# A change to a kernel

A Trainium2 kernel in raw Bass. Each change is traced through the code before it is run; then its result is given, and at the end why.

## The inputs

From the reference program:

~~~python
D_MODEL = 1024
BATCH = 1
SEQ = 256
DEPTH = 2
PLE_DIM = 256
NORM_EPS = 1e-6
N_EVEN = (DEPTH + 1) // 2
N_ODD = DEPTH // 2
CHUNK = 64
MIX_WIDTH = D_MODEL
GLA_HEADS = 4
GLA_DV = MIX_WIDTH // (2 * GLA_HEADS)
GLA_DK = GLA_DV // 2
GLA_GATE_RANK = 16
GLA_GATE_NORM = 16.0
RET_HEADS = 4
RET_DV = MIX_WIDTH // (2 * RET_HEADS)
RET_DK = RET_DV // 2
ROPE_BASE = 10000.0
EVEN_SPLIT_SIZES = (GLA_HEADS * GLA_DK, GLA_HEADS * GLA_DK, GLA_HEADS * GLA_DV, GLA_HEADS * GLA_DV, GLA_GATE_RANK, RET_HEADS * RET_DK, RET_HEADS * RET_DK, RET_HEADS * RET_DV, RET_HEADS * RET_DV)
EVEN_PROJ = sum(EVEN_SPLIT_SIZES)
POOL_WINDOWS = (2, 4, 8, 16)
POOL_GROUPS = 4
POOL_WIDTH = MIX_WIDTH // 2
POOL_GROUP_WIDTH = POOL_WIDTH // POOL_GROUPS
S5_H = 16
S5_P = 64
S5_WIDTH = MIX_WIDTH - POOL_WIDTH
S5_GROUPS = S5_WIDTH // S5_H
DT_MIN = 1e-3
DT_MAX = 1e-1
PEER_HEADS = 8
PEER_NKEYS = 128
PEER_EXPERTS = PEER_NKEYS * PEER_NKEYS
PEER_TOPK = 16
PEER_DKEY = 256
PEER_BLOCK = 128
~~~

The reference program's inputs, by name, type and shape:

~~~text
x: float32 [1, 256, 1024]
p: float32 [2, 1, 256, 256]
positions: int32 [256]
norm_mix_w: float32 [2, 1024]
norm_ffn_w: float32 [2, 1024]
norm_ple_w: float32 [2, 1024]
final_norm_w: float32 [1024]
ev_w_in: float32 [1, 1024, 3088]
ev_gla_w_up: float32 [1, 16, 256]
ev_gla_b_up: float32 [1, 256]
ev_gla_norm_w: float32 [1, 128]
ev_ret_norm_w: float32 [1, 512]
ev_w_out: float32 [1, 1024, 1024]
od_w_in: float32 [1, 1024, 1024]
od_pool_w: float32 [1, 4, 128, 128]
od_pool_scale: float32 [1, 512]
od_s5_a_re: float32 [1, 32, 64]
od_s5_a_im: float32 [1, 32, 64]
od_s5_log_dt: float32 [1, 32]
od_s5_b_re: float32 [1, 32, 64, 16]
od_s5_b_im: float32 [1, 32, 64, 16]
od_s5_c_re: float32 [1, 32, 16, 64]
od_s5_c_im: float32 [1, 32, 16, 64]
od_s5_d: float32 [1, 32, 16]
od_s5_w_glu: float32 [1, 512, 512]
od_s5_b_glu: float32 [1, 512]
od_w_out: float32 [1, 1024, 1024]
peer_w_q: float32 [2, 1024, 2048]
peer_sub_keys: float32 [2, 8, 2, 128, 128]
peer_u: float32 [2, 16384, 1024]
peer_v: float32 [2, 16384, 1024]
ple_w_proj: float32 [2, 256, 1024]
ple_w_gate: float32 [2, 1024, 1024]
~~~

## The kernel

This version passes the check below. Parts that the changes do not touch are left out, as marked.

~~~python
from contextlib import ExitStack
import numpy as np
import concourse.bass as bass
from concourse import mybir
ALU = mybir.AluOpType
ACT = mybir.ActivationFunctionType
F32 = mybir.dt.float32
F32R = mybir.dt.float32r
I32 = mybir.dt.int32
U32 = mybir.dt.uint32
AX_X = mybir.AxisListType.X
P = 128
SEQ = 256
NB = SEQ // P
D = 1024
DC = D // P
DEPTH = 2
EPS = 1e-6
CHUNK = 64
HEADS = 8
HD = 64
PAIRS = HEADS // 2
GATE_RANK = 16
GATE_NORM = 16.0
NKEYS = 128
TOPK = 16
PH = 8
HP = 2 * PH
PLE = 256
S5_TILES = 16
AHEAD = 40
NG = SEQ // 4
PLE_FROM = 48
ODD_FROM = 98
WINDOWS = (2, 4, 8, 16)
TWO_PI = 2.0 * np.pi
ROUND = 1.5 * 2.0 ** 23
# ... lines 38 to 40 left out
PI_LOW = 3.1415925
LOWEST = -3.4e38
OUTPUTS = []
def plan_outputs():
    def add(taker, *names):
        OUTPUTS.extend((n, taker) for n in names)
    def transposed(site):
        add("dve", *[f"xnT{site}.{i}" for i in range(4)])
    def peer(layer):
        add("act", *[f"q{layer}.{i}" for i in range(8)])
        add("act", *[f"scores{layer}.{i}" for i in range(8)])
        add("act", *[f"routes{layer}.{i}" for i in range(2)])
    def ple(layer):
        add("act", *[f"gate{layer}.{i}" for i in range(4)])
        add("dve", *[f"ple{layer}.{i}" for i in range(4)])
# ... lines 56 to 65 left out
    add("dve", *[f"mix0.{i}" for i in range(4)])
    transposed(1)
    peer(0)
    transposed(2)
    ple(0)
    transposed(3)
    add("act", "ucT.0", "ucT.1", "udT.0", "udT.1")
    add("act", "pmT.0", "pmT.1")
    for half in range(2):
        add("dve", *[f"bu.{8 * half + j}" for j in range(8)])
        add("dve", f"ys.{half}")
    add("act", "glu.0", "glu.1")
    add("dve", *[f"mix1.{i}" for i in range(4)])
    transposed(4)
    peer(1)
    transposed(5)
    ple(1)
plan_outputs()
NUMBER = {name: n for n, (name, _) in enumerate(OUTPUTS)}
RANK = {name: sum(t == taker for _, t in OUTPUTS[:n]) for n, (name, taker) in enumerate(OUTPUTS)}
CONST = {}
def constants():
# ... lines 88 to 90 left out
    i = np.arange(CHUNK)
    scale = HD ** -0.5
    diff = i[None, None, :] - j[:, None, None]
    retmask = np.where(diff >= 0, np.exp(lg[None, :, None] * np.maximum(diff, 0)), 0.0) * scale
# ... lines 95 to 101 left out
    parts = [
        ("ident", np.eye(P)), ("iota", np.tile(p, (P, 1))), ("iota16", np.tile(p[:16], (P, 1))),
        ("gend", gend), ("kdec", kdec), ("freq", np.tile(freq, (P, 1))),
        ("retmask", retmask.reshape(P, -1)), ("qdec", qdec.reshape(P, -1)), ("starts", np.tile(starts, (P, 1))),
        ("time", np.tile(t, (P, 1))),
# ... lines 107 to 112 left out
    return (np.concatenate([a for _, a in parts], axis=1).astype(np.float32),
            np.tile(count.reshape(1, -1), (P, 1)).astype(np.float32))
NCONST = constants()[0].shape[1]
COL = {}
# ... lines 117 to 120 left out
NCOL = sum(w for _, w in COL.values())
SITES = ("mix0", "ffn0", "ple0", "mix1", "ffn1", "ple1")
def program(nc, consts, counts, cols, rows, pos, x, pT, w_even, w_ra, w_up, w_out0, w_odd, w_pool, s5_b, s5_c,
            w_glu, w_out1, w_q, keys, u_tab, v_tab, w_ple, out):
    with ExitStack() as ctx:
        def sb(name, shape, dt=F32):
            return ctx.enter_context(nc.sbuf_tensor(name, shape, dt))
        def sem(name):
            return ctx.enter_context(nc.semaphore(name))
        banks = [ctx.enter_context(nc.psum_tensor(f"bank{i}", [P, 512], F32)) for i in range(8)]
        big = sb("big", [P, 32768])
# ... lines 132 to 134 left out
        xnT = sb("xnT", [P, DC, SEQ])
# ... lines 136 to 140 left out
        def C(name):
            a, b = CONST[name]
            return cst[:, a:b]
        def K(name, i=0, n=None):
            a, w = COL[name]
            return col[:, a + i:a + (i + n if n else w)]
        def region(base, a, n):
            return base[:, a:a + n]
# ... lines 149 to 157 left out
        s_wout = sem("w_out_loaded")
# ... lines 159 to 164 left out
        s_late = sem("glu_pool_loaded")
        s_raw = [sem(f"table_slot_loaded{i}") for i in range(4)]
        s_out = sem("out_stored")
        pe_out = sem("pe_output")
        taken = {"act": sem("act_took"), "dve": sem("dve_took")}
        v_step = sem("dve_step")
# ... lines 171 to 219 left out
        s_sin = sem("s5_sin_ready")
        s_c = sem("s5_c_ready")
        s_pool = sem("pooled_ready")
# ... lines 223 to 228 left out
        def done(eng, ins, s):
            count[s] = count.get(s, 0) + 1
            ins.then_inc(s, 1)
            eng.wait_ge(s, count[s])
        def took(eng, ins, who):
            done(eng, ins, taken[who])
        def output(pe, name):
            n = NUMBER[name]
            if n >= 8:
                before, taker = OUTPUTS[n - 8]
                pe.wait_ge(taken[taker], RANK[before] + 1)
            return banks[n % 8]
        def arrive(eng, name):
            eng.wait_ge(pe_out, NUMBER[name] + 1)
            return banks[NUMBER[name] % 8]
        def ready(eng, name):
            eng.wait_ge(taken[dict(OUTPUTS)[name]], RANK[name] + 1)
        wring = [region(big, 4096 * i, 4096).rearrange("p (c n) -> p c n", c=DC) for i in range(3)]
        at = [12288]
        def place(n):
            a = at[0]
            at[0] += n
            assert at[0] <= 32768, at[0]
            return region(big, a, n)
        QT = place(1024).rearrange("p (q t) -> p q t", q=PAIRS)
        KT = place(1024).rearrange("p (q t) -> p q t", q=PAIRS)
        QI = place(1024).rearrange("p (q t) -> p q t", q=PAIRS)
        KI = place(1024).rearrange("p (b f) -> p b f", b=NB)
# ... lines 257 to 260 left out
        V = Vf.rearrange("p (b f) -> p b f", b=NB)
        MT = Vf.rearrange("p (c t) -> p c t", c=DC)
        SGf = place(2048)
        SG = SGf.rearrange("p (b f) -> p b f", b=NB)
        qrf = place(2048)
        QKB = qrf[:, 0:1024].rearrange("p (b f) -> p b f", b=NB)
        ROT = qrf[:, 1024:2048].rearrange("p (b f) -> p b f", b=NB)
        SQ = qrf
        ST = place(1024).rearrange("p (b h i) -> p b h i", b=NB, h=HEADS)
        STATE = place(1536).rearrange("p (n q e) -> p n q e", n=3, q=PAIRS)
        Of = place(2048)
        O = Of.rearrange("p (b f) -> p b f", b=NB)
# ... lines 273 to 278 left out
        wout1 = [raw[:, :].rearrange("p (c n) -> p c n", c=4), region(big, 8192, 4096).rearrange("p (c n) -> p c n", c=4)]
        cosE = region(big, 0, 4096).rearrange("p (j t) -> p j t", j=S5_TILES)
        VS = region(big, 4096, 4096)
        YS = region(big, 8192, 4096)
        ANG = region(big, 12800, 4096)
        sinE = ANG.rearrange("p (j t) -> p j t", j=S5_TILES)
        wodd = region(big, 16896, 8192).rearrange("p (c n) -> p c n", c=DC)
        WS = region(big, 16896, 4096)
        wglu = region(big, 20992, 2048).rearrange("p (c n) -> p c n", c=4)
        wpool = region(big, 23040, 512).rearrange("p (g n) -> p g n", g=4)
        PM = region(big, 23552, 1024).rearrange("p (c t) -> p c t", c=4)
# ... lines 290 to 293 left out
        MT1 = region(big, 28672, 2048).rearrange("p (c t) -> p c t", c=DC)
        INV = MT1[:, 4:8, :]
        UC = region(big, 30720, 1024).rearrange("p (c t) -> p c t", c=4)
        UD = region(big, 31744, 1024).rearrange("p (c t) -> p c t", c=4)
        P1, P2 = xnT[:, 0:4, :], xnT[:, 4:8, :]
        Z, SGL = P1, P2
# ... lines 300 to 302 left out
        SC = region(big, 20480, 4096).rearrange("p (b g k) -> p b g k", b=NB, g=HP)
        keysT = region(big, 24576, 2048).rearrange("p (g k) -> p g k", g=HP)
        CAND = region(big, 26624, 2048).rearrange("p (h c) -> p h c", h=PH)
        EQ = region(big, 28672, 2048)
        tk = [region(big, 30720 + 256 * i, 256) for i in range(8)]
        W = big[:, :].rearrange("p (b t) -> p b t", t=SEQ)
        OH1 = xnT[:, :, :].rearrange("p c t -> p (c t)").rearrange("p (b t k) -> p b t k", b=4, t=4)
        OH2 = halves[:, 4096:6144].rearrange("p (b t k) -> p b t k", b=4, t=4)
        PF = [xnT[:, i, :] for i in range(2)]
# ... lines 312 to 319 left out
        LOADS = AHEAD // 4 * 2 + (NKEYS - AHEAD) // 2
# ... lines 321 to 323 left out
        GT = region(big, 10752, 2048).rearrange("p (b f) -> p b f", b=NB)
        def sm(i, n):
            return small[:, i:i + n]
        def over_b(eng, body, start, stop, n=2):
            turns = (stop - start) // n
            with eng.Fori(0, turns) as it:
                for k in range(n):
                    body(it * n + (start + k), it + (start + k) // n, (start + k) % n)
            for b in range(start + turns * n, stop):
                body(b, b // n, b % n)
        def after(eng, s, value):
            if not isinstance(value, int) or value > 0:
                eng.wait_ge(s, value)
        block = ctx.enter_context(nc.Block())
        @block.sync
        def _(sp):
# ... lines 340 to 348 left out
            for g in range(3, 6):
                sp.wait_ge(pe_out, NUMBER[("kaT", "va.1", "ga.1")[g - 3]] + 1)
                sp.dma_start(wring[g % 3], w_even[g]).then_inc(s_win[g % 3], 16)
            for i in range(2):
                sp.wait_ge(pe_out, NUMBER[("qkb.1", "vb.1")[i]] + 1)
                sp.dma_start(wout0[i], w_out0[:, 4 * i:4 * i + 4, :]).then_inc(s_wout, 16)
            def load_wq(layer, g):
                sp.dma_start(wq[layer][g], w_q[layer, g]).then_inc(s_wq[g], 16)
            sp.wait_ge(pe_out, NUMBER["gb.1"] + 1)
            load_wq(0, 0)
            sp.wait_ge(pe_out, NUMBER["o.3"] + 1)
            load_wq(0, 1)
            for layer in range(DEPTH):
                if layer:
                    sp.wait_ge(s_ul, 2 * NKEYS)
                    sp.wait_ge(s_vl, 2 * NKEYS)
                    sp.dma_start(wout1[0], w_out1[:, 0:4, :]).then_inc(s_wout, 16)
                    sp.wait_ge(pe_out, NUMBER["xnT3.3"] + 1)
                    sp.dma_start(INV, counts).then_inc(s_counts, 16)
                    sp.wait_ge(pe_out, NUMBER["udT.1"] + 1)
                    sp.dma_start(wpool, w_pool).then_inc(s_late, 16)
                    sp.dma_start(wglu, w_glu).then_inc(s_late, 16)
                    sp.wait_ge(s_xst, 2)
                    sp.dma_start(wout1[1], w_out1[:, 4:8, :]).then_inc(s_wout, 16)
                    load_wq(1, 0)
                    load_wq(1, 1)
                    sp.wait_ge(pe_out, NUMBER["ys.1"] + 1)
                    load_wq(1, 2)
                    sp.wait_ge(pe_out, NUMBER["glu.1"] + 1)
                    load_wq(1, 3)
                else:
                    sp.wait_ge(pe_out, NUMBER["mix0.3"] + 1)
                    load_wq(0, 2)
                    load_wq(0, 3)
                sp.dma_start(keysT, keys[layer]).then_inc(s_keys, 16)
                sp.wait_ge(pe_out, NUMBER[f"mix{layer}.3"] + 1)
                b0 = NKEYS * layer
                def load(table, b, k, written, count):
                    after(sp, written, count)
                    sp.dma_start(slot[k], table[layer, bass.ds(b, 1)].rearrange("o p n -> p (o n)")).then_inc(s_raw[k], 16)
                def load_u(b, s):
                    load(u_tab, b, s, s_ul, b * 2 + (2 * b0 - 2))
                def load_v(b, s):
                    load(v_tab, b, 2 + s, s_vl, b * 2 + (2 * b0 - 2))
                def load_both(b, h_, s):
                    load_u(b + 1, 1 - s)
                    load_v(b, s)
# ... lines 396 to 406 left out
                def load_and_ple(b, q, k):
                    load_both(b, None, k % 2)
                    if k == 0:
                        sp.dma_start(big[:, bass.ds((q - PLE_FROM // 4) * D, D)],
                                     w_ple[layer, bass.ds(q - PLE_FROM // 4, 1)].rearrange("o p n -> p (o n)")
                                     ).then_inc(s_ple, 16)
                def load_and_odd(b, h_, s):
                    load_both(b, h_, s)
                    if s == 0:
                        sp.dma_start(big[:, bass.ds((h_ - ODD_FROM // 2) * D + 16896, D)],
                                     w_odd[bass.ds(h_ - ODD_FROM // 2, 1)].rearrange("o p n -> p (o n)")
                                     ).then_inc(s_odd, 16)
# ... lines 419 to 436 left out
        def _(pe):
            def emit(name, ins):
                ins.then_inc(pe_out, 1)
            def transpose_norm(site):
                for i in range(4):
                    B, c0 = i // 2, 4 * (i % 2)
                    pe.wait_ge(s_xs, 2 * site + B + 1)
                    o = output(pe, f"xnT{site}.{i}")
                    for c in range(4):
                        last = pe.transpose(o[:, c * P:(c + 1) * P], xs[:, B, (c0 + c) * P:(c0 + c + 1) * P], ident)
                    emit(f"xnT{site}.{i}", last)
                ready(pe, f"xnT{site}.3")
            def product(o, pairs):
                for i, (a, b) in enumerate(pairs):
                    last = pe.matmul(o, a, b, start=(i == 0), stop=(i == len(pairs) - 1))
                return last
            def tokens_by(name, lhs, rhs, n=DC):
                for i in range(4):
                    B, hf = i // 2, i % 2
                    o = output(pe, f"{name}.{i}")
                    emit(name, product(o[:, :], [(lhs[:, c, B * P:(B + 1) * P], rhs(c)[:, 512 * hf:512 * hf + 512])
                                                 for c in range(n)]))
# ... lines 459 to 522 left out
            for i in range(4):
# ... lines 524 to 526 left out
                def dst(p, hh):
                    return o[CHUNK * p:CHUNK * p + CHUNK, P * (hh % 4):P * (hh % 4) + P]
# ... lines 529 to 533 left out
                for other in range(2):
                    if other:
                        done(pe, last, s_rows)
                    for p in range(2):
                        n = 2 * B + p
                        for hh in heads:
                            if n and (hh + p) % 2 == other:
                                r, t0 = HD * (hh % 2), CHUNK * n
                                last = pe.matmul(dst(p, hh), QI[r:r + HD, hh // 2, t0:t0 + CHUNK],
                                                 STATE[r:r + HD, n - 1, hh // 2, :], start=False, stop=True,
                                                 skip_group_check=True)
                emit("o", last)
            pe.wait_ge(s_oready, 1)
            for i in range(4):
                B, c0 = i // 2, 4 * (i % 2)
                o = output(pe, f"oT.{i}")
                for c in range(4):
                    last = pe.transpose(o[:, c * P:(c + 1) * P], O[:, B, (c0 + c) * P:(c0 + c + 1) * P], ident)
                emit("oT", last)
            ready(pe, "oT.3")
            pe.wait_ge(s_wout, 32)
            tokens_by("mix0", MT, lambda c: wout0[c // 4][:, c % 4, :])
            for layer in range(DEPTH):
                if layer:
                    transpose_norm(3)
                    pe.wait_ge(s_odd, 16 * DC)
                    for m in range(4):
                        name = ("ucT.0", "ucT.1", "udT.0", "udT.1")[m]
                        o = output(pe, name)
                        for q in range(2):
                            f = 256 * m + P * q
                            last = product(o[:, 256 * q:256 * q + 256], [(wodd[:, c, f:f + P], xnT[:, c, :]) for c in range(DC)])
                        emit(name, last)
                    pe.wait_ge(s_late, 32)
                    pe.wait_ge(s_pool, 1)
                    for m in range(2):
                        o = output(pe, f"pmT.{m}")
                        for q in range(2):
                            last = pe.matmul(o[:, 256 * q:256 * q + 256], wpool[:, 2 * m + q, :], PM[:, 2 * m + q, :],
                                             start=True, stop=True)
                        emit("pmT", last)
                    pe.wait_ge(s_s5, 32)
                    ready(pe, "udT.1")
                    for half in range(2):
                        for j in range(8 * half, 8 * half + 8):
                            o = output(pe, f"bu.{j}")
                            r, q = 32 * (j % 4), j // 4
                            for ri in range(2):
                                last = pe.matmul(o[:, 256 * ri:256 * ri + 256], s5b[r:r + 32, q, ri, :], UD[r:r + 32, q, :],
                                                 start=True, stop=True)
                            emit("bu", last)
                        pe.wait_ge(s_xst, half + 1)
                        pe.wait_ge(s_c, 1)
                        o = output(pe, f"ys.{half}")
                        xst = VS.rearrange("p (r j t) -> p r j t", r=2, j=8)
                        for q in range(2):
                            for jj in range(4):
                                j = 4 * q + jj
                                for ri in range(2):
                                    last = pe.matmul(o[32 * jj:32 * jj + 32, 256 * q:256 * q + 256],
                                                     s5d[:, ri, 8 * half + j, :], xst[:, ri, j, :],
                                                     start=(ri == 0), stop=(ri == 1))
                        emit("ys", last)
                    pe.wait_ge(s_z, 1)
                    for m in range(2):
                        o = output(pe, f"glu.{m}")
                        for q in range(2):
                            f = 256 * m + P * q
                            last = product(o[:, 256 * q:256 * q + 256], [(wglu[:, c, f:f + P], Z[:, c, :]) for c in range(4)])
                        emit("glu", last)
                    ready(pe, "pmT.1")
                    pe.wait_ge(s_mt, 1)
                    pe.wait_ge(s_wout, 64)
                    tokens_by("mix1", MT1, lambda c: wout1[c // 4][:, c % 4, :])
                transpose_norm(1 + 3 * layer)
                for m in range(8):
                    if m % 2 == 0:
                        pe.wait_ge(s_wq[m // 2], 16 * (layer + 1))
                    o = output(pe, f"q{layer}.{m}")
                    for q in range(2):
                        f = 256 * (m % 2) + P * q
                        last = product(o[:, 256 * q:256 * q + 256], [(wq[layer][m // 2][:, c, f:f + P], xnT[:, c, :]) for c in range(DC)])
                    emit("q", last)
                pe.wait_ge(s_keys, 16 * (layer + 1))
                ready(pe, f"q{layer}.7")
                for i in range(8):
                    B, g0 = i // 4, 4 * (i % 4)
                    o = output(pe, f"scores{layer}.{i}")
                    for g in range(4):
                        last = pe.matmul(o[:, P * g:P * g + P], qT[:, g0 + g, B * P:(B + 1) * P], keysT[:, g0 + g, :],
                                         start=True, stop=True)
                    emit("scores", last)
                b0 = NKEYS * layer
                def hidden(b, s, bank_free, hi=uh, lo=ul):
                    after(pe, bank_free, b + (b0 - 1))
                    for half in range(2):
                        pe.wait_ge(s_ul, b * 2 + (2 * b0 + half + 1))
                        for c in range(4):
                            u_hi, u_lo = [u[half][:, c * P:(c + 1) * P] for u in (hi, lo)]
                            x_hi, x_lo = xh[:, 4 * half + c, :], xl[:, 4 * half + c, :]
                            pe.matmul(banks[s][:, 0:SEQ], u_lo, x_hi, start=(half == 0 and c == 0), stop=False)
                            pe.matmul(banks[s][:, 0:SEQ], u_hi, x_lo, start=False, stop=False)
                            last = pe.matmul(banks[s][:, 0:SEQ], u_hi, x_hi, start=False, stop=(half == 1 and c == 3))
                        last.then_inc(s_uused, 1)
                def gated(b, s, first=False, final=False, hi=vh, lo=vl):
                    pe.wait_ge(s_p, b + (b0 + 1))
                    for hf in range(2):
                        pe.wait_ge(s_vl, b * 2 + (2 * b0 + hf + 1))
                        for B in range(NB):
                            acc = banks[4 + 2 * B + hf][:, :]
                            p_hi, p_lo = [x[s][:, B * P:(B + 1) * P] for x in (ph, pl)]
                            pe.matmul(acc, p_lo, hi[hf], start=first, stop=False, skip_group_check=True)
                            pe.matmul(acc, p_hi, lo[hf], start=False, stop=False, skip_group_check=True)
                            last = pe.matmul(acc, p_hi, hi[hf], start=False, stop=final, skip_group_check=True)
                        last.then_inc(s_vused, 1)
# ... lines 649 to 660 left out
                ready(pe, f"routes{layer}.1")
                def gate_group(g, k, first):
                    for rows_ready in (s_first, s_second):
                        pe.wait_ge(rows_ready, g + (NG * layer + 1))
                    if not first:
                        pe.wait_ge(s_wmul, g + (NG * layer - 3))
                    for t in range(4):
                        last = pe.matmul(banks[k][:, P * t:P * t + P], OH1[:, k, t, :], OH2[:, k, t, :].bitcast(F32),
                                         start=True, stop=True)
                    last.then_inc(s_wps, 1)
# ... lines 671 to 678 left out
                def both(b, h_, s):
                    hidden(b + 1, 1 - s, s_p)
                    gated(b, s)
# ... lines 682 to 689 left out
        def _(act):
            def step(ins):
                done(act, ins, a_step)
            def copy_out(name, dst, src=None, func=ACT.Copy, **kw):
                o = arrive(act, name)
                took(act, act.activation(dst, (o[:, :] if src is None else src(o)), func, **kw), "act")
            def norm_rstd(site):
                act.wait_ge(s_var, site + 1)
                done(act, act.activation(sm(4, 2), sm(2, 2), ACT.Sqrt), s_rstd)
            norm_rstd(0)
            act.wait_ge(s_rope_ang, 1)
            act.activation(trig[2], trig[0], ACT.Sin).then_inc(s_rope_sin, 1)
            act.activation(trig[3], trig[0], ACT.Sin, scale=0.5).then_inc(s_rope_sin, 1)
            copy_out("qaT", qraw.rearrange("p q t -> p (q t)"), scale=HD ** -0.5)
            copy_out("kaT", kraw.rearrange("p q t -> p (q t)"))
# ... lines 705 to 713 left out
            act.activation(gl, gd, ACT.Exp).then_inc(s_ge, 1)
            act.activation(gz, gd, ACT.Exp, scale=-1.0).then_inc(s_ge, 1)
            act.activation(ge, ge, ACT.Exp).then_inc(s_ge, 1)
            act.activation(sm(16, 8), gg.rearrange("p (q n i) -> p (q n) i", q=2, i=CHUNK)[:, :, CHUNK - 1],
# ... lines 718 to 736 left out
            for B in range(NB):
                copy_out(f"sT.{B}", ST[:, B, :, :].rearrange("p h i -> p (h i)"))
            for i in range(4):
                copy_out(f"o.{i}", O[:, i // 2, 512 * (i % 2):512 * (i % 2) + 512])
            act.wait_ge(s_cen, 1)
            done(act, act.activation(SQ, Of, ACT.Square), s_sq)
            act.wait_ge(s_hvar, 1)
            done(act, act.activation(sm(40, 16), sm(24, 16), ACT.Sqrt), s_hrstd)
            for i in range(4):
                B, c0 = i // 2, 4 * (i % 2)
                o = arrive(act, f"oT.{i}")
                took(act, act.activation(MT[:, c0:c0 + 4, B * P:(B + 1) * P],
                                         o[:, :].rearrange("p (c t) -> p c t", c=4), ACT.Copy), "act")
            for layer in range(DEPTH):
                if layer:
                    norm_rstd(3)
                    step(act.activation(cosE.rearrange("p j t -> p (j t)"), ANG, ACT.Sin, scale=0.5))
                    done(act, act.activation(ANG, ANG, ACT.Sin), s_sin)
                    step(act.activation(cosE, cosE, ACT.Square))
                    done(act, act.activation(cosE, cosE, ACT.Copy, scale=-2.0, bias=1.0), s_sin)
                    for m in range(2):
                        copy_out(f"ucT.{m}", UC[:, 2 * m:2 * m + 2, :].rearrange("p c t -> p (c t)"))
                    for m in range(2):
                        copy_out(f"udT.{m}", UD[:, 2 * m:2 * m + 2, :].rearrange("p c t -> p (c t)"))
                    for m in range(2):
                        o = arrive(act, f"pmT.{m}")
                        step(act.activation(MT1[:, 2 * m, :], o[:, 0:256], ACT.Copy, scale=K("pscale", 2 * m, 1)))
                        took(act, act.activation(MT1[:, 2 * m + 1, :], o[:, 256:512], ACT.Copy,
                                                 scale=K("pscale", 2 * m + 1, 1)), "act")
                    ready(act, "ys.1")
                    done(act, act.activation(Z, Z, ACT.Gelu), s_z)
                    for m in range(2):
                        o = arrive(act, f"glu.{m}")
                        for q in range(2):
                            ins = act.activation(SGL[:, 2 * m + q, :], o[:, 256 * q:256 * q + 256], ACT.Sigmoid,
                                                 bias=K("bglu", 2 * m + q, 1))
                            if q:
                                took(act, ins, "act")
                            else:
                                step(ins)
                norm_rstd(1 + 3 * layer)
# ... lines 778 to 787 left out
                def high(b, k, turn, parts, signal, used, back):
                    act.wait_ge(s_raw[k], turn * 16 + 16 * (LOADS * layer + 1))
                    for half in range(2):
                        after(act, used, b * 2 + (2 * b0 + half + 1 - 2 * back))
                        act.activation(parts[half], slot[k][:, 512 * half:512 * half + 512], ACT.Copy).then_inc(signal, 1)
                def high_u_ahead(b, q, k):
                    high(b, k, q, halves_of[k % 2][0], s_uh, s_uused, 2)
                def high_v_ahead(b, q, k):
                    high(b, k, q + AHEAD // 4, halves_of[k % 2][0], s_vh, s_vused, 2)
                def high_u(b, h_, s):
                    high(b, s, h_, uh, s_uh, s_uused, 1)
                def high_v(b, h_, s):
                    high(b, 2 + s, h_, vh, s_vh, s_vused, 1)
                def gelu(b, s, dst):
                    act.wait_ge(s_uused, b * 2 + (2 * b0 + 2))
                    act.activation(dst, banks[s][:, 0:SEQ], ACT.Gelu).then_inc(s_gelu, 1)
                def ahead(b, q, k):
                    high_u_ahead(b + 1, q + (k + 1) // 4, (k + 1) % 4)
                    gelu(b, k % 2, big[:, bass.ds(b * SEQ, SEQ)])
                act.wait_ge(pe_out, NUMBER[f"q{layer}.7"] + 1)
                act.preload_act_table(ACT.Gelu)
                high_u_ahead(0, 0, 0)
# ... lines 810 to 819 left out
                def second_rows(g, k, before):
                    rows_ = OH2[:, k % 4, :, :]
                    act.wait_ge(s_far, g + (NG * layer + 1))
                    act.activation(rows_, rows_.bitcast(F32), ACT.Abs).then_inc(s_near, 1)
                    if before:
                        act.wait_ge(s_wps, g + (NG * layer - 1))
                        gates_out(g - 2, (k - 2) % 4)
                    act.wait_ge(s_near, g + (NG * layer + 1))
                    act.activation(rows_, rows_.bitcast(F32), ACT.Relu, scale=-1.0, bias=1.0).then_inc(s_second, 1)
                def gates_out(g, k):
                    act.activation(W[:, AHEAD:NKEYS, bass.ds(g * 4, 4)],
                                   banks[k][:, :].rearrange("p (t b) -> p b t", t=4)[:, AHEAD:NKEYS, :],
                                   ACT.Copy).then_inc(s_wsb, 1)
                for g in range(4):
                    second_rows(g, g, g >= 2)
# ... lines 835 to 847 left out
                def gelu_v(b, h_, s):
                    gelu(b, s, banks[s][:, 0:SEQ])
                    high_v(b, h_, s)
                def u_gelu_v(b, h_, s):
                    high_u(b + 1, h_ + s, 1 - s)
                    gelu_v(b, h_, s)
# ... lines 854 to 862 left out
        def _(pool):
# ... lines 864 to 869 left out
            def step(ins):
                done(pool, ins, p_step)
# ... lines 872 to 886 left out
            def s5_output_map():
                pool.wait_ge(s_p, 112)
                pool.wait_ge(s_s5, 32)
                cre, cim, ncre, ncim = [sm(i, 16).unsqueeze(2).to_broadcast([P, S5_TILES, 32])
                                        for i in (276, 292, 460, 476)]
                step(pool.tensor_tensor(s5t, s5c[:, 1, :, :], cim, ALU.mult))
                step(pool.tensor_tensor(s5d[:, 0, :, :], s5c[:, 0, :, :], cre, ALU.mult))
                step(pool.tensor_tensor(s5d[:, 0, :, :], s5d[:, 0, :, :], s5t, ALU.subtract))
                step(pool.tensor_tensor(s5t, s5c[:, 0, :, :], ncim, ALU.mult))
                step(pool.tensor_tensor(s5d[:, 1, :, :], s5c[:, 1, :, :], ncre, ALU.mult))
                done(pool, pool.tensor_tensor(s5d[:, 1, :, :], s5d[:, 1, :, :], s5t, ALU.add), s_c)
            def pooling():
                ready(pool, "udT.1")
                pool.wait_ge(s_counts, 16)
                src, dst = UC, P1
                for k, w in enumerate((1, 2, 4, 8)):
                    step(pool.tensor_copy(dst[:, k:4, 0:w], src[:, k:4, 0:w]))
                    step(pool.tensor_tensor(dst[:, k:4, w:SEQ], src[:, k:4, w:SEQ], src[:, k:4, 0:SEQ - w], ALU.add))
                    src, dst = dst, (P2 if dst is P1 else P1)
                for g in range(4):
                    s_ = P1 if g % 2 == 0 else P2
                    step(pool.tensor_tensor(PM[:, g, :], s_[:, g, :], INV[:, g, :], ALU.mult))
                done(pool, pool.tensor_tensor(PM, PM, UC, ALU.subtract), s_pool)
            for layer in range(DEPTH):
                def low_u(b, q, k):
                    hi, lo = halves_of[k % 2]
                    for half in range(2):
                        pool.wait_ge(s_uh, b * 2 + (2 * NKEYS * layer + half + 1))
                        pool.tensor_tensor(lo[half], slot[k][:, 512 * half:512 * half + 512], hi[half].bitcast(F32),
                                           ALU.subtract).then_inc(s_ul, 1)
                over_b(pool, low_u, 0, AHEAD, 4)
                ready(pool, f"routes{layer}.1")
                def distances(g, k, first):
                    if not first:
                        pool.wait_ge(s_wps, g + (NG * layer - 3))
                    pool.tensor_tensor(OH2[:, k % 4, :, :], C("iota").unsqueeze(1).to_broadcast([P, 4, NKEYS]),
                                       routesT[:, 1, bass.ds(g * 4, 4)].unsqueeze(2).to_broadcast([P, 4, NKEYS]),
                                       ALU.subtract).then_inc(s_far, 1)
# ... lines 925 to 934 left out
        def _(dve):
            def step(ins):
                done(dve, ins, v_step)
            def bcast(ap, shape, axis):
                return ap.unsqueeze(axis).to_broadcast(shape)
            def norm_scale(site):
                for B in range(NB):
                    step(dve.tensor_tensor_reduce(xs[:, B, :], h[:, B, :], h[:, B, :], 1.0, 0.0, ALU.mult, ALU.add,
                                                  sm(B, 1)))
                step(dve.tensor_scalar(sm(0, 2), sm(0, 2), 1.0 / D, EPS, ALU.mult, ALU.add))
                done(dve, dve.reciprocal(sm(2, 2), sm(0, 2)), s_var)
                dve.wait_ge(s_rstd, site + 1)
            def norm(site):
                norm_scale(site)
                for B in range(NB):
                    done(dve, dve.tensor_scalar(xs[:, B, :], h[:, B, :], sm(4 + B, 1), None, ALU.mult), s_xs)
                for i in range(4):
                    B, c0 = i // 2, 4 * (i % 2)
                    o = arrive(dve, f"xnT{site}.{i}")
                    w = K(SITES[site], c0, 4)
                    took(dve, dve.tensor_tensor(xnT[:, c0:c0 + 4, B * P:(B + 1) * P],
                                                o[:, :].rearrange("p (c t) -> p c t", c=4),
                                                bcast(w, [P, 4, P], 2), ALU.mult), "dve")
            def add_to_h(name):
                for i in range(4):
                    o = arrive(dve, f"{name}.{i}")
                    hv = h[:, i // 2, 512 * (i % 2):512 * (i % 2) + 512]
                    took(dve, dve.tensor_tensor(hv, hv, o[:, :], ALU.add), "dve")
            def reduce_angle(ang, k):
                step(dve.tensor_scalar(k, ang, 1.0 / TWO_PI, ROUND, ALU.mult, ALU.add))
                step(dve.tensor_scalar(k, k, -ROUND, None, ALU.add))
                for c in (C1, C2, C3):
                    step(dve.scalar_tensor_tensor(out=ang, in0=k, scalar=-c, in1=ang, op0=ALU.mult, op1=ALU.add))
                return dve.tensor_scalar(ang, ang, PI_LOW, -PI_LOW, ALU.min, ALU.max)
# ... lines 969 to 1097 left out
            step(dve.tensor_tensor(O, O, bcast(mix_row, [P, NB, D], 1), ALU.mult))
            done(dve, dve.tensor_tensor(Of, Of, SGf, ALU.mult), s_oready)
            add_to_h("mix0")
            for layer in range(DEPTH):
                if layer:
                    norm(3)
                    v4 = VS.rearrange("p (r j t) -> p r j t", r=2, j=8)
                    y4 = YS.rearrange("p (r j t) -> p r j t", r=2, j=8)
                    w4 = WS.rearrange("p (r j t) -> p r j t", r=2, j=8)
                    for half in range(2):
                        if half == 0:
                            dve.wait_ge(s_sin, 2)
                        m1 = WS[:, 0:512].rearrange("p (r t) -> p r t", r=2)
                        m2 = WS[:, 512:1024].rearrange("p (r t) -> p r t", r=2)
                        for j in range(8):
                            o = arrive(dve, f"bu.{8 * half + j}")
                            b3 = o[:, :].rearrange("p (r t) -> p r t", r=2)
                            step(dve.tensor_tensor(m1, b3, bcast(cosE[:, 8 * half + j, :], [P, 2, SEQ], 1), ALU.mult))
                            took(dve, dve.tensor_tensor(m2, b3, bcast(sinE[:, 8 * half + j, :], [P, 2, SEQ], 1), ALU.mult), "dve")
                            step(dve.tensor_tensor(v4[:, 0, j, :], m1[:, 0, :], m2[:, 1, :], ALU.add))
                            step(dve.tensor_tensor(v4[:, 1, j, :], m1[:, 1, :], m2[:, 0, :], ALU.subtract))
                            mag = sm(148 + 8 * half + j, 1).to_broadcast([P, SEQ])
                            for ri in range(2):
                                ins = dve.tensor_tensor_scan(y4[:, ri, j, :], mag, v4[:, ri, j, :], 0.0, ALU.mult, ALU.add)
                                step(ins)
                        for ri in range(2):
                            step(dve.tensor_tensor(v4[:, ri, :, :], y4[:, ri, :, :], cosE[:, 8 * half:8 * half + 8, :], ALU.mult))
                            step(dve.tensor_tensor(w4[:, ri, :, :], y4[:, ri, :, :], sinE[:, 8 * half:8 * half + 8, :], ALU.mult))
                        step(dve.tensor_tensor(v4[:, 0, :, :], v4[:, 0, :, :], w4[:, 1, :, :], ALU.subtract))
                        done(dve, dve.tensor_tensor(v4[:, 1, :, :], v4[:, 1, :, :], w4[:, 0, :, :], ALU.add), s_xst)
                        if half == 0:
                            dve.wait_ge(s_pool, 1)
                        o = arrive(dve, f"ys.{half}")
                        for q in range(2):
                            f = 2 * half + q
                            ins = dve.scalar_tensor_tensor(out=Z[:, f, :], in0=UD[:, f, :], scalar=K("dskip", f, 1),
                                                           in1=o[:, 256 * q:256 * q + 256], op0=ALU.mult, op1=ALU.add)
                            if q:
                                took(dve, ins, "dve")
                            else:
                                step(ins)
                    dve.wait_ge(s_z, 1)
                    ready(dve, "glu.1")
                    done(dve, dve.tensor_tensor(MT1[:, 4:8, :], Z, SGL, ALU.mult), s_mt)
                    add_to_h("mix1")
                norm(1 + 3 * layer)
                dve.wait_ge(s_xh, layer + 1)
                done(dve, dve.tensor_tensor(xl, xnT[:, :, :], xh.bitcast(F32), ALU.subtract), s_xl)
                idx = tk[0].bitcast(U32).rearrange("p (g k) -> p g k", g=HP)
                top = tk[1].rearrange("p (g k) -> p g k", g=HP)
# ... lines 1148 to 1201 left out
                iota = C("iota")
                def onehots(g, k, first):
                    if not first:
                        dve.wait_ge(s_wps, g + (NG * layer - 3))
                    for t in range(4):
                        ins = dve.tensor_scalar(OH1[:, k % 4, t, :], iota, routesT[:, 0, bass.ds(g * 4 + t, 1)],
                                                routesT[:, 2, bass.ds(g * 4 + t, 1)], ALU.is_equal, ALU.mult)
                    ins.then_inc(s_first, 1)
                def times_hidden(g, k):
                    dve.wait_ge(s_wsb, g + (NG * layer + 1))
                    wv = W[:, 0:AHEAD, bass.ds(g * 4, 4)]
                    dve.tensor_tensor(wv, banks[k][:, :].rearrange("p (t b) -> p b t", t=4)[:, 0:AHEAD, :], wv,
                                      ALU.mult).then_inc(s_wmul, 1)
# ... lines 1215 to 1226 left out
                def low(b, k, hi, lo, from_act, signal):
                    for half in range(2):
                        dve.wait_ge(from_act, b * 2 + (2 * b0 + half + 1))
                        dve.tensor_tensor(lo[half], slot[k][:, 512 * half:512 * half + 512], hi[half].bitcast(F32),
                                          ALU.subtract).then_inc(signal, 1)
                def two_parts(b, s, src):
                    dve.tensor_copy(ph[s], src).then_inc(s_pf, 1)
                    dve.wait_ge(s_pf, b + (b0 + 1))
                    dve.tensor_tensor(pl[s], src, ph[s].bitcast(F32), ALU.subtract).then_inc(s_p, 1)
                def stored(b, q, k):
                    s = k % 2
                    after(dve, s_vused, b * 2 + (2 * b0 - 2))
                    two_parts(b, s, W[:, bass.ds(b, 1), :].rearrange("p o t -> p (o t)"))
                    low(b, k, *halves_of[s], s_vh, s_vl)
                def gate_and_v(b, h_, s):
                    dve.wait_ge(s_gelu, b + (b0 + 1))
                    dve.wait_ge(s_vused, b * 2 + (2 * b0 - 2))
                    dve.tensor_tensor(PF[s], banks[s][:, 0:SEQ], W[:, bass.ds(b, 1), :].rearrange("p o t -> p (o t)"),
                                      ALU.mult).then_inc(s_pm, 1)
                    dve.wait_ge(s_pm, b + ((NKEYS - AHEAD) * layer - AHEAD + 1))
                    two_parts(b, s, PF[s])
                    low(b, 2 + s, vh, vl, s_vh, s_vl)
                def u_gate_v(b, h_, s):
                    low(b + 1, 1 - s, uh, ul, s_uh, s_ul)
                    gate_and_v(b, h_, s)
# ... lines 1252 to 1275 left out
def kernel(x, p, positions, norm_mix_w, norm_ffn_w, norm_ple_w, final_norm_w,
# ... lines 1277 to 1282 left out
    def arr(a):
        return np.asarray(a)
    def tiles(a):
        a = arr(a)
        return a.reshape(-1, P, a.shape[-1]).transpose(1, 0, 2)
    def column(a):
        return arr(a).reshape(-1, P).T
# ... lines 1290 to 1298 left out
    rows = np.concatenate([np.tile(arr(ev_gla_norm_w)[0], 4), arr(ev_ret_norm_w)[0], arr(final_norm_w)])
# ... lines 1300 to 1307 left out
    data = {
        "consts": consts, "counts": counts.reshape(P, 4, SEQ), "cols": cols, "rows": np.tile(rows, (P, 1)),
# ... lines 1310 to 1325 left out
    args = {n[3:]: nc.dram_tensor(n, a.shape, mybir.dt.from_np(a.dtype), kind="ExternalInput").ap()
            for n, a in data.items()}
    out = nc.dram_tensor("out", (1, SEQ, D), F32, kind="ExternalOutput").ap()
# ... lines 1329 to 1332 left out
~~~

## The check

Each version is built for the chip and then run in the instruction-level simulator with its race detector on. The run must end, and the outputs must be finite and agree with the reference within bounds. A version can fail by a data race, a semaphore race, a deadlock, NaN or inf, wrong values, a read of memory that it has not written, or a refusal by the build. The simulator fills memory that was never written with NaN and refuses most reads of bytes that still belong to an earlier tile. The race detector takes semaphore waits and drains, with what follows from them, as order. Queue order serves between TensorE's matmuls and transposes, except in the row-tile case below; on another engine it does not order a compute instruction's write after an earlier compute instruction's read, whatever the distance. It also counts as data races, when nothing orders them, two engines on one PSUM bank and 32-partition quadrant, reads included; two matmuls from different row tiles of one tiling mode into one bank and quadrant; and two Pool instructions in which different Q7 cores both read or both write the same 16 partitions, the cores being counted from each operand's start partition. A wait on an engine's compute instruction covers its earlier compute instructions. Most reads of SBUF or PSUM bytes last written under another tensor's name are refused, padding included.

## Change 1, to the kernel above

~~~diff
--- before.py
+++ after.py
@@ -69,10 +69,14 @@
     transposed(2)
     ple(0)
     transposed(3)
-    add("act", "ucT.0", "ucT.1", "udT.0", "udT.1")
-    add("act", "pmT.0", "pmT.1")
+    add("act", "udT.0", "udT.1")
     for half in range(2):
         add("dve", *[f"bu.{8 * half + j}" for j in range(8)])
+        if half == 0:
+            add("act", "ucT.0", "ucT.1")
+        else:
+            add("act", "pmT.0", "pmT.1")
+            add("dve", *[f"mixp.{i}" for i in range(4)])
         add("dve", f"ys.{half}")
     add("act", "glu.0", "glu.1")
     add("dve", *[f"mix1.{i}" for i in range(4)])
@@ -365,7 +369,7 @@
                     sp.dma_start(wout1[0], w_out1[:, 0:4, :]).then_inc(s_wout, 16)
                     sp.wait_ge(pe_out, NUMBER["xnT3.3"] + 1)
                     sp.dma_start(INV, counts).then_inc(s_counts, 16)
-                    sp.wait_ge(pe_out, NUMBER["udT.1"] + 1)
+                    sp.wait_ge(pe_out, NUMBER["ucT.1"] + 1)
                     sp.dma_start(wpool, w_pool).then_inc(s_late, 16)
                     sp.dma_start(wglu, w_glu).then_inc(s_late, 16)
                     sp.wait_ge(s_xst, 2)
@@ -557,21 +561,15 @@
                 if layer:
                     transpose_norm(3)
                     pe.wait_ge(s_odd, 16 * DC)
-                    for m in range(4):
-                        name = ("ucT.0", "ucT.1", "udT.0", "udT.1")[m]
-                        o = output(pe, name)
-                        for q in range(2):
-                            f = 256 * m + P * q
-                            last = product(o[:, 256 * q:256 * q + 256], [(wodd[:, c, f:f + P], xnT[:, c, :]) for c in range(DC)])
-                        emit(name, last)
-                    pe.wait_ge(s_late, 32)
-                    pe.wait_ge(s_pool, 1)
-                    for m in range(2):
-                        o = output(pe, f"pmT.{m}")
-                        for q in range(2):
-                            last = pe.matmul(o[:, 256 * q:256 * q + 256], wpool[:, 2 * m + q, :], PM[:, 2 * m + q, :],
-                                             start=True, stop=True)
-                        emit("pmT", last)
+                    def odd_in(name, first):
+                        for m in range(2):
+                            o = output(pe, f"{name}.{m}")
+                            for q in range(2):
+                                f = first + 256 * m + P * q
+                                last = product(o[:, 256 * q:256 * q + 256],
+                                               [(wodd[:, c, f:f + P], xnT[:, c, :]) for c in range(DC)])
+                            emit(name, last)
+                    odd_in("udT", 512)
                     pe.wait_ge(s_s5, 32)
                     ready(pe, "udT.1")
                     for half in range(2):
@@ -582,6 +580,20 @@
                                 last = pe.matmul(o[:, 256 * ri:256 * ri + 256], s5b[r:r + 32, q, ri, :], UD[r:r + 32, q, :],
                                                  start=True, stop=True)
                             emit("bu", last)
+                        if half == 0:
+                            odd_in("ucT", 0)
+                        else:
+                            pe.wait_ge(s_late, 32)
+                            pe.wait_ge(s_pool, 1)
+                            for m in range(2):
+                                o = output(pe, f"pmT.{m}")
+                                for q in range(2):
+                                    last = pe.matmul(o[:, 256 * q:256 * q + 256], wpool[:, 2 * m + q, :], PM[:, 2 * m + q, :],
+                                                     start=True, stop=True)
+                                emit("pmT", last)
+                            ready(pe, "pmT.1")
+                            pe.wait_ge(s_wout, 48)
+                            tokens_by("mixp", MT1, lambda c: wout1[0][:, c, :], n=4)
                         pe.wait_ge(s_xst, half + 1)
                         pe.wait_ge(s_c, 1)
                         o = output(pe, f"ys.{half}")
@@ -601,10 +613,9 @@
                             f = 256 * m + P * q
                             last = product(o[:, 256 * q:256 * q + 256], [(wglu[:, c, f:f + P], Z[:, c, :]) for c in range(4)])
                         emit("glu", last)
-                    ready(pe, "pmT.1")
                     pe.wait_ge(s_mt, 1)
                     pe.wait_ge(s_wout, 64)
-                    tokens_by("mix1", MT1, lambda c: wout1[c // 4][:, c % 4, :])
+                    tokens_by("mix1", MT1[:, 4:8, :], lambda c: wout1[1][:, c, :], n=4)
                 transpose_norm(1 + 3 * layer)
                 for m in range(8):
                     if m % 2 == 0:
@@ -750,14 +761,12 @@
             for layer in range(DEPTH):
                 if layer:
                     norm_rstd(3)
-                    step(act.activation(cosE.rearrange("p j t -> p (j t)"), ANG, ACT.Sin, scale=0.5))
+                    done(act, act.activation(cosE.rearrange("p j t -> p (j t)"), ANG, ACT.Sin, scale=0.5), s_sin)
                     done(act, act.activation(ANG, ANG, ACT.Sin), s_sin)
-                    step(act.activation(cosE, cosE, ACT.Square))
-                    done(act, act.activation(cosE, cosE, ACT.Copy, scale=-2.0, bias=1.0), s_sin)
+                    for m in range(2):
+                        copy_out(f"udT.{m}", UD[:, 2 * m:2 * m + 2, :].rearrange("p c t -> p (c t)"))
                     for m in range(2):
                         copy_out(f"ucT.{m}", UC[:, 2 * m:2 * m + 2, :].rearrange("p c t -> p (c t)"))
-                    for m in range(2):
-                        copy_out(f"udT.{m}", UD[:, 2 * m:2 * m + 2, :].rearrange("p c t -> p (c t)"))
                     for m in range(2):
                         o = arrive(act, f"pmT.{m}")
                         step(act.activation(MT1[:, 2 * m, :], o[:, 0:256], ACT.Copy, scale=K("pscale", 2 * m, 1)))
@@ -896,7 +905,7 @@
                 step(pool.tensor_tensor(s5d[:, 1, :, :], s5c[:, 1, :, :], ncre, ALU.mult))
                 done(pool, pool.tensor_tensor(s5d[:, 1, :, :], s5d[:, 1, :, :], s5t, ALU.add), s_c)
             def pooling():
-                ready(pool, "udT.1")
+                ready(pool, "ucT.1")
                 pool.wait_ge(s_counts, 16)
                 src, dst = UC, P1
                 for k, w in enumerate((1, 2, 4, 8)):
@@ -1101,6 +1110,9 @@
             for layer in range(DEPTH):
                 if layer:
                     norm(3)
+                    dve.wait_ge(s_sin, 1)
+                    step(dve.tensor_tensor(cosE, cosE, cosE, ALU.mult))
+                    step(dve.tensor_scalar(cosE, cosE, -2.0, 1.0, ALU.mult, ALU.add))
                     v4 = VS.rearrange("p (r j t) -> p r j t", r=2, j=8)
                     y4 = YS.rearrange("p (r j t) -> p r j t", r=2, j=8)
                     w4 = WS.rearrange("p (r j t) -> p r j t", r=2, j=8)
@@ -1127,6 +1139,8 @@
                         done(dve, dve.tensor_tensor(v4[:, 1, :, :], v4[:, 1, :, :], w4[:, 0, :, :], ALU.add), s_xst)
                         if half == 0:
                             dve.wait_ge(s_pool, 1)
+                        else:
+                            add_to_h("mixp")
                         o = arrive(dve, f"ys.{half}")
                         for q in range(2):
                             f = 2 * half + q
~~~

### Trace

1. Hunks, in order.
 - plan_outputs: output order becomes udT, bu.0-7, ucT, ys.0, bu.8-15, pmT, mixp.0-3, ys.1. This renumbers `banks[n % 8]`, RANK and NUMBER.
 - sync: the wpool/wglu loads wait for ucT.1, not udT.1.
 - PE: `odd_in` replaces the four-way loop. udT (columns 512..1023 of wodd) comes first; the s_late and s_pool waits and pmT move out.
 - PE: ucT (columns 0..511 of wodd) goes after bu.0-7. pmT and a half product mixp from wout1[0] go after bu.8-15, with a new wait `s_wout, 48`.
 - PE: mix1 covers only MT1[:, 4:8] with wout1[1].
 - ACT: cosE Sin now raises s_sin; the Square and Copy on cosE are gone; udT is copied before ucT.
 - Pool: pooling waits for ucT.1.
 - DVE: two in-place ops on cosE after `wait_ge(s_sin, 1)`; `add_to_h("mixp")` before ys.1.

2. Do numbering and consumer order agree? Take bu.0 as position 0. Then ucT.0/1 are 8 and 9, ys.0 is 10, bu.8 is 11, bu.15 is 18, pmT is 19 and 20, mixp is 21-24, ys.1 is 25, glu is 26 and 27, mix1 is 28-31. PE emits in that order. ACT takes udT, ucT, pmT, glu; DVE takes bu.0-7, ys.0, bu.8-15, mixp, ys.1, mix1. Both match RANK order.

3. Is there a cycle over banks? ucT.0 waits for bu.0 taken, ys.0 for bu.2, bu.13 for ucT.0, bu.15 (18-8=10) for ys.0 taken. DVE takes ys.0 after s_pool, which needs ucT.1 and s_counts only. pmT.0 waits for bu.8 and mixp.0-3 wait for bu.10-13; ys.1 waits for bu.14, glu.0 for bu.15, glu.1 for pmT.0. DVE at mixp has already finished bu.15. No cycle appears in the printed lines.

4. Cosine. ACT's `done(... s_sin)` for cosE brings s_sin to 1, and the ANG Sin, queued after a wait on that completion, brings it to 2. DVE's wait of 1 follows norm(3), which ACT has served in norm_rstd(3). cosE*cosE and then -2x+1 are fp32 SBUF operands, each closed by `step`; the `s_sin, 2` wait still precedes the sinE reads. What writes ANG (s5_angles) is left out, but its order against ACT is unaltered. 1-2sin² is the same formula as before, so this holds.

5. Pooling writes P1 and P2, which are xnT. The last PE reader of xnT is now ucT.1. Pool's `ready(pool, "ucT.1")` means that ACT has taken it, after pe_out for its last matmul. PM at 23552..24575 lies inside wodd chunks 6 and 7, and is written after the same wait. wpool (23040) and wglu (20992) also lie in wodd, and sync now waits for `NUMBER["ucT.1"] + 1`. These three overlays were moved together with ucT.

6. One more overlay on wodd: `WS = region(big, 16896, 4096)`, where `wodd = region(big, 16896, 8192)` with c of 1024 columns. So WS is exactly chunks c=0..3 of wodd. `m1 = WS[:, 0:512]` is big 16896..17407 = wodd[:, 0, 0:512], the very columns that ucT reads for c=0. m2 is wodd[:, 0, 512:1024], which only udT reads.

7. Is the DVE write of m1 held until ucT is done? The DVE loop at j=0: `arrive(dve, "bu.0")`, then `step(dve.tensor_tensor(m1, b3, ...))`. Its waits are s_sin 2 and pe_out for bu.0. In the old order, all four wodd products preceded bu.0 on PE, so pe_out for bu.0 covered the wodd reads. Now only udT precedes it. Nothing on DVE waits for ucT before the s_pool wait, which comes after all of half 0's writes to `WS`.

8. PE's side. `odd_in("ucT", 0)` calls `output(pe, "ucT.0")`, at position 8, which waits for bu.0 taken. bu.0 is taken by the m2 op at j=0, after the m1 op. Hence before ucT.0's first matmul m1 has already replaced wodd[:, 0, 0:512]: that write is ordered, and it makes ucT wrong on every schedule. DVE then goes on: at j=1, m1 is written again after pe_out for bu.1, which PE raised before ucT. ucT.0's `wodd[:, 0, 0:128]` read has waited only for bu.0. No semaphore orders the j=1 write against that read in either direction. ucT.1 waits for bu.1, and is equally unordered against j=2's write.

9. The end of half 0 adds to it: `w4[:, ri, :, :]` writes all 4096 columns of WS, wodd chunks 0..3, after bu.7 arrives, with no wait for ucT.1. PE's ucT products for c=1..3 are unordered against it too. These engines have independent instruction streams ordered only through semaphores, as the Trainium skill's architecture page states, so program text gives no help.

10. The wait `s_wout, 48`. Two loads of layer 0 give 32, wout1[0] adds 16, and wout1[1] another 16. sync issues wout1[1] after s_xst 2, which needs only bu.8-15; nothing makes it wait for wout1[0]'s completion or for PE's wait. The skill's DMA page says that with two DMAs in flight on one semaphore, early completions of the later can fill the count of the earlier. So 48 could be met by mixed increments: a semaphore race as well, though later in the program than step 8.

11. The rest. mixp reads MT1[:, 0:4] after `ready(pe, "pmT.1")`, and ACT's steps cover the earlier pscale writes. wout1[0] in raw is written by sync only. mix1 with MT1[:, 4:8] waits for s_mt and s_wout 64. mixp plus mix1 add to the same total in h. DVE's write of MT1[4:8] follows s_pool, so INV has been read.

12. Weighing. The unordered m1/w4 writes over wodd against ucT reads are met on every schedule, in half 0. Wrong values follow from the same overlay, but the race detector reports during the run, before outputs are compared. The s_wout race comes later. The forecast is a data race on big between DVE's WS writes and PE's ucT reads of wodd.

Verdict before the run: it fails with a data race (chance of passing: 3 in 100).

### Result

The version failed with a data race.

~~~text
RaceCondition: Single-core race (core 0)
WRITE(big) without proper synchronization with prior op READ(big) which is PE instruction #5477, but this WRITE is only synchronized with PE instructions through #5464.
Prior Instruction I-2151 :  PE Matmult wait:S[dve_took]>=29 out=[dt.float32@bank6_set:[[512, 128], [1, 256]]] in=[dt.float32@xnT_set:[[2048, 128], [1, 256]], dt.float32@big_set+16896:[[32768, 128], [1, 128]]] start_tensor_calc=True stop_tensor_calc=False tile_size=(128, 128) tile_position=(0, 0) 
Current Instruction I-5927 : DVE TensorTensor wait:S[pe_output]>=80 out=[dt.float32@big_set+16896:[[32768, 128], [1, 512]]] in=[dt.float32@bank7_set:[[512, 128], [1, 512]], dt.float32@big_set+256:[[32768, 128], [0, 2], [1, 256]]] op=AluOpType.mult  update:S[dve_step]++1
~~~

## Trying a fix

Step 8 found this. The current instruction, waiting for pe_output 80, is the m1 write after bu.1; the prior one, waiting for dve_took 29, is ucT.0's read at big 16896. Step 9's w4 overlay and step 10's s_wout count of 48 also need mending.

~~~diff
--- before.py
+++ after.py
@@ -374,4 +374,5 @@
                     sp.dma_start(wglu, w_glu).then_inc(s_late, 16)
                     sp.wait_ge(s_xst, 2)
+                    sp.wait_ge(s_wout, 48)
                     sp.dma_start(wout1[1], w_out1[:, 4:8, :]).then_inc(s_wout, 16)
                     load_wq(1, 0)
@@ -1120,6 +1121,6 @@
                         if half == 0:
                             dve.wait_ge(s_sin, 2)
-                        m1 = WS[:, 0:512].rearrange("p (r t) -> p r t", r=2)
-                        m2 = WS[:, 512:1024].rearrange("p (r t) -> p r t", r=2)
+                        m1 = WS[:, 512:1024].rearrange("p (r t) -> p r t", r=2)
+                        m2 = WS[:, 1536:2048].rearrange("p (r t) -> p r t", r=2)
                         for j in range(8):
                             o = arrive(dve, f"bu.{8 * half + j}")
@@ -1133,4 +1134,6 @@
                                 ins = dve.tensor_tensor_scan(y4[:, ri, j, :], mag, v4[:, ri, j, :], 0.0, ALU.mult, ALU.add)
                                 step(ins)
+                        if half == 0:
+                            arrive(dve, "ucT.1")
                         for ri in range(2):
                             step(dve.tensor_tensor(v4[:, ri, :, :], y4[:, ri, :, :], cosE[:, 8 * half:8 * half + 8, :], ALU.mult))
~~~

m1 and m2 now lie in columns 512..1023 of wodd chunks 0 and 1, which only udT reads, before bu.0. The w4 writes wait for ucT.1, which needs no DVE work past bu.1, so no cycle arises. The last w_out1 load starts after the first has landed, so 48 has one meaning. No space is added. The four mixp outputs shift later banks by four, as the main risk; left-out lines might depend on those numbers. Chance of passing: 86 in 100.

The patched version passed the check.

The run confirms that moving `m1` and `m2`, with the wait for ucT.1 before `w4`, closes the race; no chip ran it. The patch cures the fault and keeps the change, but half 0's `w4` work no longer overlaps the ucT products. "step 10's s_wout count of 48 also need mending" is false: that count is already ordered through `s_counts`, `s_pool` and `s_xst`, so on a chip `sp.wait_ge(s_wout, 48)` is redundant. No run tested a hunk alone.

## Why change 1 failed

The rule is the checker's: a wait on an output covers PE's instructions up to that output and none later. In the passing kernel all four wodd products came before bu.0 on PE, so `arrive(dve, "bu.0")` protected their reads.

A chip would be harmed. ucT.0 waits until bu.0 is taken, which follows m1 at j=0, so some weights are already overwritten whatever the timing (not run).

The trace in hindsight. The forecast was right. Steps 6 to 8 decided it, and step 8 named the very pair in the message.

Step 10 is false. "s_xst 2, which needs only bu.8-15" omits DVE's half 0, where `dve.wait_ge(s_pool, 1)` follows Pool's `pool.wait_ge(s_counts, 16)`. Sync issues INV after wout1[0]; both span 128 partitions, so by the Trainium skill's DMA page both use 16 engines, and each engine's strongly ordered increment lands after its earlier writes. So "nothing makes it wait for wout1[0]'s completion" also fails: 48 is reached before wout1[1] is issued. Step 12's "The s_wout race comes later" falls with it. The patched version added a wait there, so its run does not test the point.

Step 11's word on `raw` rests partly on left-out lines.

To carry over. When a matmul is moved later on PE, list every buffer overlaid on its operands and check that each writer's wait still covers the moved read. A wait on an output now emitted before that read no longer does.
